# A change to a kernel

A Trainium2 kernel in raw Bass. Each change is traced through the code before it is run; then its result is given, and at the end why.

## The inputs

From the reference program:

~~~python
D_MODEL = 2048
BATCH = 1
SEQ = 256
DEPTH = 1
DEC_BATCH = 8
DEC_SEQ = 8
PAST_LEN = 1024
PAGE_SIZE = 128
HEAD_DIM = 64
A_HEADS = 16
A_PATTERNS = ((128, 1), (512, 4), (2048, 16))
A_WIN = max(w for w, _ in A_PATTERNS)
B_HEADS = 16
B_KV_HEADS = 2
B_GROUP = B_HEADS // B_KV_HEADS
B_WIN = 128
A_WIDTH = A_HEADS * HEAD_DIM
B_WIDTH = B_HEADS * HEAD_DIM
B_KV_WIDTH = B_KV_HEADS * HEAD_DIM
MIX_WIDTH = A_WIDTH + B_WIDTH
IN_WIDTH = 3 * A_WIDTH + B_WIDTH + 2 * B_KV_WIDTH
ATTN_SCALE = HEAD_DIM ** -0.5
N_BUCKETS = 32
MAX_EXACT = N_BUCKETS // 2
MAX_DISTANCE = A_WIN
MEM_LEN = 256
MEM_HEADS = 4
MEM_HEAD_DIM = 128
MEM_WIDTH = MEM_HEADS * MEM_HEAD_DIM
PEER_HEADS = 8
PEER_NKEYS = 128
PEER_EXPERTS = PEER_NKEYS * PEER_NKEYS
PEER_DKEY = 256
PEER_TOPK = 16
TOKEN_BLOCK = 128
BLK = 128
EPS = 1e-6
kernel_name = "hybrid_dilated_swa_peer_decoder_step"
~~~

The reference program's inputs, by name, type and shape:

~~~text
x_prompt: float32 [1, 256, 2048]
x_sample: float32 [8, 8, 2048]
cache_a_k: float32 [1, 8, 1024, 16, 64]
cache_a_v: float32 [1, 8, 1024, 16, 64]
cache_b_k: float32 [1, 8, 128, 2, 64]
cache_b_v: float32 [1, 8, 128, 2, 64]
cache_mem_k: float32 [1, 8, 256, 4, 128]
cache_mem_v: float32 [1, 8, 256, 4, 128]
mem_prompt: float32 [1, 256, 2048]
ln_mix: float32 [1, 2048]
w_in: float32 [1, 2048, 4352]
ln_a_out: float32 [1, 1024]
ln_b_out: float32 [1, 1024]
w_out: float32 [1, 2048, 2048]
b_sinks: float32 [1, 16]
rel_bias: float32 [32, 32]
ln_cross: float32 [1, 2048]
ln_mem: float32 [1, 2048]
w_cq: float32 [1, 2048, 512]
w_ckv: float32 [1, 2048, 1024]
w_co: float32 [1, 512, 2048]
ln_ffn: float32 [1, 2048]
w_pq: float32 [1, 2048, 2048]
sub_keys_1: float32 [1, 128, 128]
sub_keys_2: float32 [1, 128, 128]
expert_u: float32 [1, 16384, 2048]
expert_v: float32 [1, 16384, 2048]
ln_final: float32 [2048]
~~~

## The kernel

This version passes the check below. Parts that the changes do not touch are left out, as marked.

~~~python
import math
from contextlib import ExitStack
import numpy as np
import concourse.bass as bass
from concourse import mybir
F32 = mybir.dt.float32
U32 = mybir.dt.uint32
ALU = mybir.AluOpType
ACT = mybir.ActivationFunctionType
AX_X = mybir.AxisListType.X
P = 128
D = 2048
KT = D // P
NP_TOK, NS_TOK = 256, 64
NT = NP_TOK + NS_TOK
REQ, QPR = 8, 8
# ... lines 17 to 23 left out
T_QA, T_KA, T_QB, T_KB, T_VA, T_VB, T_IN = 0, 8, 16, 24, 25, 33, 34
VW = 9 * P
USED = 768
FIRST = 256
NEWK = NS_TOK
SW = NEWK + USED
WIN = 15 * QPR
C_IN, C_OUT, C_CQ, C_CO, C_PQ = 8, 42, 58, 62, 66
WR_N = 4
PH, PK, NKEY = 8, 16, 128
SLOTS = PH * PK
# ... lines 35 to 56 left out
def pair_in_buffer(p):
    if p < OF_THREE:
        return p - 2
    return -1 if p == OF_THREE else p - 3
# ... lines 61 to 66 stand in the diff
         + tiles_of("out", 1, 0, 9) + tiles_of("pq", 0, 4, 8) + tiles_of("out", 1, 9, 16) + tiles_of("pq", 0, 8, 10)
         + tiles_of("cq", 1, 0, 4) + tiles_of("pq", 0, 10, 14) + tiles_of("co", 1, 0, 16) + tiles_of("pq", 0, 14, 16)
         + tiles_of("pq", 1, 0, 16))
DONE = {tile: W_OUT + i + 1 for i, tile in enumerate(TILES)}
def weights_of(tile):
    stage, g, f = tile
    return stage, g, f // 4 if stage == "co" else f
STREAM = list(dict.fromkeys(weights_of(tile) for tile in TILES))
POS = {chunk: C_OUT + i for i, chunk in enumerate(STREAM)}
FREED = {weights_of(tile): DONE[tile] for tile in TILES}
# ... lines 77 to 85 stand in the diff
W_END = W_OUT + len(TILES)
W_U, W_V = W_END, W_END + NCH
GROUPS = [(0, 0, 1), (0, 1, 1), (0, 2, 2), (0, 4, 2), (0, 6, 2), (2, 0, 2), (2, 2, 2), (1, 0, 2), (1, 2, 2), (1, 4, 2), (1, 6, 2)]
OF_FIRST, OF_SAMPLE = 5, 7
# ... lines 90 to 99 left out
def build(nc, d):
    with ExitStack() as ctx:
        def sem(name):
            return ctx.enter_context(nc.semaphore(name))
# ... lines 104 to 107 left out
        WR = region("WR", WR_N * D)
        HT = region("HT", KT * NT)
        BIG = region("BIG", NCH * DENSE + (URING + 2) * D)
        OT = BIG[:, 0:KT * NT]
        QK = BIG[:, 5120:16000]
        VT_flat = BIG[:, 16000:19456]
        KV = BIG[:, 19456:19456 + 8 * SW + 6 * 1024]
# ... lines 115 to 129 left out
        mem_x = QK[:, 0:KT * MEM]
        mem_h = QK[:, KT * MEM:2 * KT * MEM]
# ... lines 132 to 140 left out
        def norm_room(at, n):
            sq_g = BIG[:, at:at + 4 * n].rearrange("p (r t) -> p r t", r=4)
            acc_g = BIG[:, at + 4 * n:at + 6 * n].rearrange("p (r t) -> p r t", r=2)
            return sq_g, acc_g, BIG[:, at + 6 * n:at + 8 * n], BIG[:, at + 8 * n:at + 10 * n]
        sq2, acc2, rms2, rs2 = zip(norm_room(16832, P), norm_room(18112, REST))
        sq_own = [BIG[:, 32256 + k * P:32384 + k * P] if k < 4 else HT[:, 1392 + k * P:1520 + k * P] for k in range(KT)]
        sq_rest = [BIG[:, 24576 + k * REST:24576 + (k + 1) * REST] for k in range(KT)]
# ... lines 148 to 158 stand in the diff
        probsT_p = VTF[:, 1536:2304].rearrange("p (s c) -> p s c", s=2)
        bias_sa, bias_sb = HT[:, 0:USED + WIN], HT[:, 888:888 + P + WIN]
        head_mask = HT[:, 1136:1392]
        qpad_a = [HT[:, 1392 + i * 256:1648 + i * 256] for i in range(2)]
# ... lines 163 to 165 left out
        kr = [KV[:, j * SW:(j + 1) * SW] for j in range(8)]
# ... lines 167 to 177 left out
        probsT_c = [BIG[:, at:at + 512].rearrange("p (b c) -> p b c", b=2) for at in (16000, 10240)]
# ... lines 179 to 183 left out
        vm = [[BIG[:, at:at + 1024] for at in ats] for ats in ((4096, 13440, 22528, 23552), (6656, 14784, 4096, 13440))]
        qp_first = [BIG[:, at + f % 8 * P:at + (f % 8 + 1) * P] for at, lo in ((6656, 0), (16832, 8)) for f in range(lo, lo + 8)]
# ... lines 186 to 199 left out
        pos = tk[:, 896:1024].bitcast(U32).rearrange("p (h k) -> p h k", h=PH)
# ... lines 201 to 231 left out
        big = ctx.enter_context(nc.psum_tensor("big", [P, 2048], F32))[:, :]
        bank = [half[:, i * 512:(i + 1) * 512] for half in (low, big) for i in range(4)]
        GROUP, CROSS, FFN = 0, 1, 2
        def tile_out(stage, g, f):
            if g == FIRST_TILE:
                at = f % 2 if stage == "pq" else (5, 6, 0)[(f - 6) % 3] if stage == "co" and f >= 6 else 5 + f % 2
            else:
                at = (2, 3, 7)[f % 3] if stage in ("out", "co") else 2 + f % 2
            return bank[at][:, 0:WIDTH[g]]
# ... lines 241 to 250 left out
        s_const, s_x, s_tab = sem("consts_in"), sem("x_in"), sem("tables_in")
        s_memx = [sem(f"mem_in{i}") for i in range(4)]
        s_mask, s_kb, s_vb = sem("mask_in"), sem("kb_in"), sem("vb_in")
        s_w = [sem(f"chunk_in{i}") for i in range(WR_N)]
        s_used = sem("chunk_used")
        s_eps = sem("eps_set")
        s_sq, s_sqadd, s_ss = sem("squares"), sem("squares_added"), sem("square_sums")
        s_facc, s_fxg = sem("final_squares_added"), sem("final_x_times_gain")
        s_rms, s_rs, s_h = sem("rms"), sem("inv_rms"), sem("normed")
        s_ev = sem("evacuated")
# ... lines 261 to 266 stand in the diff
        s_T, s_Tev, s_O, s_Oev = sem("p_turned"), sem("p_turned_kept"), sem("p_out"), sem("p_out_kept")
        s_kr = [sem(f"keys_in{j}") for j in range(8)]
        s_vr = [sem(f"values_in{j}") for j in range(6)]
        s_krused, s_vrused = sem("keys_used"), sem("values_used")
        s_newk = sem("new_keys")
# ... lines 272 to 312 left out
        def chunk_wait(eng, c):
            eng.wait_ge(s_w[c % WR_N], 16 * (c // WR_N + 1))
        def stream_wait(eng, pos):
            eng.wait_ge(s_w[slot_at(pos)], arrivals(pos))
            return slot_at(pos) * D
# ... lines 318 to 321 left out
        KEPT = {v: i + 1 for i, v in enumerate((0, 1, 2, 3, 5, 4, 6, 7, 9, 8))}
# ... lines 323 to 331 left out
        def _(sp):
# ... lines 333 to 335 left out
            def first_chunk(c):
                sp.dma_start(WR[:, c * D:(c + 1) * D], d["wall"][c]).then_inc(s_w[c], 16)
# ... lines 338 to 342 left out
            for c in range(1, WR_N):
                first_chunk(c)
            sp.dma_start(XT[:, :], d["xT"]).then_inc(s_x, 16)
            sp.dma_start(tab[:, 0:n_tab], d["tables"]).then_inc(s_tab, 16)
            for c in range(WR_N, C_IN):
                sp.wait_ge(s_used, c - WR_N + 1)
                sp.dma_start(WR[:, (c % WR_N) * D:(c % WR_N + 1) * D], d["wall"][c]).then_inc(s_w[c % WR_N], 16)
            with sp.Fori(0, 8) as i:
                for r in range(WR_N):
                    sp.wait_ge(s_used, i * WR_N + (C_IN + r - WR_N + 1))
                    sp.dma_start(WR[:, r * D:(r + 1) * D], d["wall"][bass.ds(i * WR_N + (C_IN + r), 1)].rearrange("o p w -> (o p) w")).then_inc(s_w[r], 16)
                    for name in ("ka", "va"):
                        src = d[name + "_flat"][bass.ds(i * WR_N + r, 1)].rearrange("o p w -> (o p) w")
                        dst = d[name + "_out"][bass.ds(i * WR_N + r, 1)].rearrange("o p w -> (o p) w")
                        sp.dma_start(dst, src).then_inc(s_copy, 16)
# ... lines 358 to 363 stand in the diff
            sp.wait_ge(s_vtev, 9)
            sp.dma_start(d["v_new"], VT_flat[:, 0:2 * VW]).then_inc(s_attout, 16)
            sp.dma_start(d["v_new_s"], VT_flat[0:NS_TOK, 2 * VW:3 * VW]).then_inc(s_attout, 16)
# ... lines 367 to 375 left out
            for chunk in STREAM:
                pos, (stage, g, f) = POS[chunk], chunk
                before = pos - WR_N
                if before == POS["pq", 0, 1]:
                    sp.wait_ge(s_used, FREED["pq", 0, 1])
                    mem_values(0, 1, 4)
                if before == POS["cq", 1, 0]:
                    sp.wait_ge(s_used, FREED["out", 1, 15])
# ... lines 384 to 395 left out
                if before < C_OUT:
                    sp.wait_ge(s_max, (4, 8, HEADS, HEADS)[pos - C_OUT])
                else:
                    sp.wait_ge(s_used, FREED[STREAM[before - C_OUT]])
                slot = slot_at(pos)
                sp.dma_start(WR[:, slot * D:(slot + 1) * D], d["wall"][IN_WALL[stage] + f]).then_inc(s_w[slot], 16)
            def table_chunk(table, first, i, r):
                slot = slot_at(C_END + r)
                sp.wait_ge(s_used, i * WR_N + (first + r - WR_N + 1))
                row = bass.ds(i * WR_N + r, 1) if not isinstance(i, int) else slice(i * WR_N + r, i * WR_N + r + 1)
                sp.dma_start(WR[:, slot * D:(slot + 1) * D], d[table][row].rearrange("o p w -> (o p) w")).then_inc(s_w[slot], 16)
            with sp.Fori(0, NCH // WR_N) as i:
                for r in range(WR_N):
                    table_chunk("uT", W_U, i, r)
            for r in range(WR_N):
                table_chunk("vC", W_V, 0, r)
            with sp.Fori(1, NCH // WR_N) as i:
                for r in range(0, WR_N, 2):
# ... lines 414 to 424 left out
        def _(pool):
# ... lines 426 to 430 left out
            for j in KEY_ORDER:
                pool.dma_start(kr[j][:, NEWK:SW], d["kaT"][0, j, :, FIRST:PAST]).then_inc(s_kr[j], 16)
            pool.wait_ge(s_used, W_OUT)
# ... lines 434 to 437 left out
            pool.wait_ge(s_newk, 8)
# ... lines 439 to 442 left out
            for n in range(1, REQ + 1):
                if n < REQ:
                    for at, j in enumerate(KEY_ORDER):
                        pool.wait_ge(s_krused, 8 * (n - 1) + at + 1)
                        pool.dma_start(kr[j][:, NEWK:SW], d["kaT"][n, j, :, FIRST:PAST]).then_inc(s_kr[j], 16)
# ... lines 448 to 451 left out
            for n in range(ROWS):
                if n < SLOTS:
                    c = next(c for c, (t, h, k) in enumerate(GROUPS) if t == 0 and h <= n // PK < h + k)
# ... lines 455 to 467 left out
        def _(act):
# ... lines 469 to 481 left out
            def roots(which, width):
# ... lines 483 to 485 left out
                nc.scalar.activation(rms[:, 0:width], bank[2][:, 0:width], ACT.Sqrt, bias=eps, scale=1.0 / D).then_inc(s_rms, 1)
# ... lines 487 to 500 left out
            def root(g, u):
# ... lines 502 to 505 left out
                nc.scalar.activation(rms2[g][:, 0:parts * n], sum_out(g, u), ACT.Sqrt, bias=eps, scale=float(parts) / D).then_inc(s_grms[g], 1)
            act.wait_ge(s_eps, 1)
            squares("mem", mem_x, MEM)
            roots("mem", MEM)
            act.wait_ge(s_memcol, 1)
            nc.scalar.activation(mem_rms_col, bank[3][:, 0:4], ACT.Sqrt, bias=eps, scale=1.0 / D).then_inc(s_memrc, 1)
# ... lines 512 to 517 stand in the diff
                nc.scalar.activation(mem_v[:, n * 512:(n + 1) * 512], bank[4 + n], ACT.Copy, scale=mem_rs_col[:, 2 * n:2 * n + 1]).then_inc(s_memev, 1)
            act.wait_ge(s_memev, 6)
            act.dma_start(d["mk_out"], mem_kT).then_inc(s_memout, 16)
            act.dma_start(d["mv_out"], mem_v).then_inc(s_memout, 16)
            for n in range(9):
# ... lines 523 to 527 left out
                nc.scalar.activation(VT[0:m, t, q * 512:q * 512 + w], bank[3 + n % 2][0:m, 0:w], ACT.Copy).then_inc(s_vtev, 1)
            def exp_p(p):
                parts, b = probs_p(p), 16 * (p % 2)
                act.wait_ge(s_max, p + 1)
                for s in range(2):
                    for q in range(2):
                        c = b + 2 * s + q
                        ins = nc.scalar.activation(parts[q][:, s], parts[q][:, s], ACT.Exp, bias=stat[:, c:c + 1], scale=1.0, accum_out=stat[:, c + 4:c + 5])
                if p >= 8:
                    for s in range(2):
                        c, h = b + 2 * s, p % 8 + 8 * s
                        ins = nc.scalar.activation(stat[:, c + 8:c + 10], stat[:, c:c + 2], ACT.Exp, bias=sink_prompt[:, h:h + 1], scale=1.0)
                ins.then_inc(s_exp, 1)
            def turned_p(p):
                for s in range(2):
# ... lines 543 to 545 left out
                    nc.scalar.activation(probsT_p[:, s, :], bank[s][:, 0:384], ACT.Copy).then_inc(s_Tev, 1)
# ... lines 547 to 557 left out
            def exp_c(v):
# ... lines 559 to 562 left out
                nc.scalar.activation(probs_c[:, nb, :], score_out(v), ACT.Exp, bias=stat[:, 64 + nb:65 + nb], scale=MEM_SCALE, accum_out=stat[:, 66 + nb:67 + nb]).then_inc(s_cexp, 1)
            def turned_c(v):
# ... lines 565 to 569 left out
                nc.scalar.activation(probsT_of(v), turn_out(v), ACT.Copy).then_inc(s_cTev, 1)
            for n in range(REQ):
                b = 16 + 8 * (n % 2)
                act.wait_ge(s_smax, 2 * n + 1)
                nc.scalar.activation(s_a, s_a, ACT.Exp, bias=stat[:, b:b + 1], scale=1.0, accum_out=stat[:, b + 2:b + 3]).then_inc(s_sexp, 1)
                act.wait_ge(s_smax, 2 * n + 2)
                nc.scalar.activation(s_b, s_b, ACT.Exp, bias=stat[:, b + 1:b + 2], scale=1.0, accum_out=stat[:, b + 3:b + 4])
                nc.scalar.activation(stat[:, b + 4:b + 5], stat[:, b + 1:b + 2], ACT.Exp, bias=sink_sample, scale=1.0).then_inc(s_sexp, 1)
# ... lines 578 to 584 left out
                nc.scalar.activation(pT_a[0:NEWK, 0:P], bank[2][0:NEWK, 0:P], ACT.Copy)
                nc.scalar.activation(pT_a[:, P:384], bank[2][:, P:384], ACT.Copy).then_inc(s_sTev, 1)
                act.wait_ge(s_sT, 3 * n + 2)
                nc.scalar.activation(pT_a[:, 384:896], bank[3][:, 0:512], ACT.Copy).then_inc(s_sTev, 1)
                act.wait_ge(s_sT, 3 * n + 3)
                nc.scalar.activation(pT_b[:, 0:P], bank[7][:, 256:384], ACT.Copy)
                nc.scalar.activation(pT_b[0:NEWK, P:2 * P], bank[7][0:NEWK, 384:512], ACT.Copy).then_inc(s_sTev, 1)
# ... lines 592 to 607 left out
            def keep_query(g, f):
                act.wait_ge(s_used, DONE["pq", g, f])
                src = tile_out("pq", g, f)
                if g == FIRST_TILE:
                    nc.scalar.activation(qp_first[f], src, ACT.Copy).then_inc(s_pev[0], 1)
                else:
                    nc.scalar.activation(qp[:, f, :], src[:, 0:P], ACT.Copy)
                    nc.scalar.activation(qs[:, f // 2 % (PH // 2), f % 2, f // PH, :], src[:, P:REST], ACT.Copy).then_inc(s_pev[1], 1)
            def keep_scores(c):
                t, h, n = GROUPS[c]
                act.wait_ge(s_sc, c + 1)
                nc.scalar.activation(sc[t][:, h * 256:(h + n) * 256], key_bank(c)[:, 0:256 * n], ACT.Copy).then_inc(s_scev, 1)
            def keep_rows(i, to, src):
                act.wait_ge(s_xt, i)
                nc.scalar.activation(to, src, ACT.Copy).then_inc(s_ht, 1)
# ... lines 623 to 642 left out
            for it in range(7):
# ... lines 644 to 647 left out
                if 4 + it - 2 in V_REQ:
                    r = V_REQ.index(4 + it - 2)
                    act.wait_ge(s_cV, r + 1)
                    nc.scalar.activation(o_req, bank[5], ACT.Copy).then_inc(s_cVev, 1)
# ... lines 652 to 666 left out
            def dense_gelu(lo, hi):
                with act.Fori(lo // UB, hi // UB) as i:
                    for r in range(UB):
                        act.wait_ge(s_used, i * UB + (W_U + r + 1))
# ... lines 671 to 680 left out
            def weigh_hots(g):
                act.wait_ge(s_hot, g + 1)
                for j in range(4):
                    x = hot[0][g % 2][:, j]
                    nc.scalar.activation(x, x, ACT.Copy, scale=turned[2][:, 4 * g + j:4 * g + j + 1]).then_inc(s_weighed, 1)
            weigh_hots(0)
            weigh_hots(1)
            for c in range(MAP_LO, NCH):
                for g in maps_of(c):
# ... lines 690 to 693 left out
                    nc.scalar.activation(C_by[:, c:NCH, 4 * g:4 * g + 4], src, ACT.Copy).then_inc(s_gcp, 1)
                act.wait_ge(s_used, W_U + c + 1)
# ... lines 696 to 705 left out
            act.wait_ge(s_used, W_V)
            act.dma_start(g_row, d["fin_row"].partition_broadcast(P)).then_inc(s_grow, 16)
            with act.Fori(1, NCH // WR_N) as i:
                for r in range(1, WR_N, 2):
                    slot = slot_at(C_END + r)
                    act.wait_ge(s_used, i * WR_N + (W_V + r - WR_N + 1))
                    act.dma_start(WR[:, slot * D:(slot + 1) * D], d["vC"][bass.ds(i * WR_N + r, 1)].rearrange("o p w -> (o p) w")).then_inc(s_w[slot], 16)
# ... lines 713 to 715 left out
            nc.scalar.activation(stat[:, 43:44], stat[:, 40:41], ACT.Sqrt, bias=eps, scale=1.0 / D).then_inc(s_yrms, 1)
            for i in range(PAIRS):
# ... lines 718 to 720 left out
                for z in range(2):
                    ins = nc.scalar.activation(x_gain[:, k + z, :], XT_by[:, k + z, P:NT], ACT.Copy, scale=G_FIN[:, k + z:k + z + 1])
                ins.then_inc(s_fxg, 1)
            act.wait_ge(s_fss, 1)
            nc.scalar.activation(rms_f, final_sum, ACT.Sqrt, bias=eps, scale=1.0 / D).then_inc(s_frms, 1)
        @block.vector
        def _(dve):
# ... lines 728 to 765 left out
            def group_norm(g, u, k):
                x, gain = ((OT, G_AB), (XT, G_CROSS), (XT, G_FFN))[u]
                at = WIDTH[g] if u == GROUP and k >= 8 else 0
                out = h_own[k] if u == CROSS and g == FIRST_TILE else (OT if u == GROUP else HT)[:, k * NT:(k + 1) * NT][:, COLS[g]]
                nc.vector.scalar_tensor_tensor(out=out, in0=x[:, k * NT:(k + 1) * NT][:, COLS[g]],
                                               scalar=gain[:, k:k + 1], in1=rs2[g][:, at:at + WIDTH[g]], op0=ALU.mult, op1=ALU.mult).then_inc(s_gh[g], 1)
            def add_to_stream(g, u, k):
                stage = "out" if u == CROSS else "co"
                dve.wait_ge(s_used, DONE[stage, g, k])
# ... lines 775 to 788 left out
            for n in range(4):
                dve.wait_ge(s_used, n + 1)
                nc.vector.tensor_tensor(mem_kT[:, n * MEM:(n + 1) * MEM], bank[n % 2][:, 0:MEM], mem_rs, ALU.mult).then_inc(s_memev, 1)
            norm("mix", XT, G_MIX, HT, NT)
            dve.wait_ge(s_used, W_IN)
            with dve.Fori(0, 8) as i:
                for r in range(4):
                    dve.wait_ge(s_used, i * 4 + (W_IN + r + 1))
                    nc.vector.tensor_scalar(QK[:, bass.ds(i * (4 * NT) + r * NT, NT)], bank[r % 2][:, 0:NT], 1.0, None, ALU.mult).then_inc(s_ev, 1)
            for f in (T_IN - 2, T_IN - 1):
# ... lines 799 to 818 stand in the diff
                ndv[0] += 1
                ins.then_inc(s_dv, 1)
                return ndv[0]
            def by_block(a):
                return a.rearrange("p (s q) -> p s q", s=2)
            def step_p(p):
                now, last = p < HEADS, p >= 1
                b, bl = 16 * (p % 2), 16 * ((p + 1) % 2)
                if now:
                    wide, narrow = probs_p(p)
# ... lines 829 to 835 stand in the diff
                    sc_p = big[:, (p % 2) * 1024:(p % 2 + 1) * 1024].rearrange("p (s c) -> p s c", s=2)
                    m1 = mark(nc.vector.scalar_tensor_tensor(out=wide, in0=sc_p[:, :, 0:256], scalar=SCALE, in1=bias, op0=ALU.mult, op1=ALU.add))
                    m2 = mark(nc.vector.scalar_tensor_tensor(out=narrow, in0=sc_p[:, :, 256:384], scalar=SCALE, in1=bias[:, :, 128:256], op0=ALU.mult, op1=ALU.add))
# ... lines 839 to 853 left out
                if now:
                    dve.wait_ge(s_dv, m4)
                    mx = stat[:, b:b + 4]
                    if p >= 8:
                        sink = minus_sink[:, p % 8:p % 8 + 9:8].unsqueeze(2).broadcast_to([P, 2, 2])
# ... lines 859 to 867 left out
            def out_p(p):
                dve.wait_ge(s_O, p + 1)
                nc.vector.tensor_copy(OT[:, p * NT:p * NT + NP_TOK], bank[2 + p % 2][:, 0:256]).then_inc(s_Oev, 1)
# ... lines 871 to 876 left out
            def pads(n):
# ... lines 878 to 881 left out
                t0 = NP_TOK + QPR * n
                src_a = QK[:, T_QA * NT:T_KA * NT].rearrange("p (j t) -> p j t", t=NT)
                src_b = QK[:, T_QB * NT:T_KB * NT].rearrange("p (j t) -> p j t", t=NT)
                for s in range(2):
                    rows = slice(64 * s, 64 * s + 64)
                    pa = qpad_a[n % 2][rows, :].rearrange("p (j c) -> p j c", c=32)[:, :, QPR * s:QPR * s + QPR]
                    nc.vector.tensor_copy(pa, src_a[rows, :, t0:t0 + QPR]).then_inc(s_qpad, 1)
                    pb = qpad_b[n % 2][rows, 64 * s:64 * s + 64].rearrange("p (j q) -> p j q", q=QPR)
                    nc.vector.tensor_copy(pb, src_b[rows, :, t0:t0 + QPR]).then_inc(s_qpad, 1)
            def softmax_s(n):
# ... lines 892 to 896 left out
                nc.vector.scalar_tensor_tensor(out=s_a[:, 0:NEWK], in0=bank[0][:, 0:NEWK], scalar=SCALE, in1=bias_sa[:, USED + w0:USED + w0 + NEWK], op0=ALU.mult, op1=ALU.add)
                nc.vector.scalar_tensor_tensor(out=s_a[:, NEWK:320], in0=bank[0][:, NEWK:320], scalar=SCALE, in1=bias_sa[:, 0:FIRST], op0=ALU.mult, op1=ALU.add)
                link(nc.vector.scalar_tensor_tensor(out=s_a[:, 320:SW], in0=bank[1], scalar=SCALE, in1=bias_sa[:, FIRST:USED], op0=ALU.mult, op1=ALU.add))
# ... lines 900 to 903 left out
                nc.vector.scalar_tensor_tensor(out=s_b[:, 0:P], in0=bank[0][:, 320:320 + P], scalar=SCALE, in1=bias_sb[:, 0:P], op0=ALU.mult, op1=ALU.add)
                link(nc.vector.scalar_tensor_tensor(out=s_b[:, P:P + NEWK], in0=bank[0][:, 320 + P:512], scalar=SCALE, in1=bias_sb[:, P + w0:P + w0 + NEWK], op0=ALU.mult, op1=ALU.add))
                link(nc.vector.tensor_reduce(stat[:, 53:54], s_b, AX_X, ALU.max))
                nc.vector.tensor_scalar(stat[:, b + 1:b + 2], stat[:, 53:54], sink_sample, -1.0, ALU.max, ALU.mult).then_inc(s_smax, 1)
            def pair_s(n):
# ... lines 909 to 918 left out
                for s in range(2):
                    rows = slice(64 * s, 64 * s + 64)
# ... lines 921 to 939 left out
            def keep_cross_query(g, f):
                dve.wait_ge(s_used, DONE["cq", g, f])
# ... lines 942 to 1055 left out
            def sums_of(c):
# ... lines 1057 to 1062 left out
                nc.vector.tensor_tensor(gexp[t][:, hs], best[:, hs], best[:, hs, 0:1].broadcast_to([P, n, PK]), ALU.subtract).then_inc(s_gx, 1)
                e = slice(h * PK, (h + n) * PK)
                at = [slice(z * SLOTS + h * PK, z * SLOTS + (h + n) * PK) for z in range(2)]
# ... lines 1066 to 1070 left out
            def experts_of(c):
# ... lines 1072 to 1074 left out
                at = [slice(z * SLOTS + h * PK, z * SLOTS + (h + n) * PK) for z in range(2)]
                oh = sc[t][:, mine].rearrange("p (s i) -> p s i", i=PK)
# ... lines 1077 to 1084 left out
            def weigh(t):
# ... lines 1086 to 1089 left out
                nc.vector.tensor_tensor(gate[t].rearrange("p (h k) -> p h k", h=n), gexp[t], stat[:, 68:68 + n].unsqueeze(2).broadcast_to([P, n, PK]), ALU.mult).then_inc(s_gates, 1)
# ... lines 1091 to 1166 left out
            nc.vector.tensor_copy(h_few.rearrange("p (k h t) -> p k h t", k=KT, h=PH), HT_by[:, :, P:P + FEW].unsqueeze(2).broadcast_to([P, KT, PH, FEW])).then_inc(s_rep, 1)
# ... lines 1168 to 1254 left out
            for q in range(4):
                x = XT_by[:, 4 * q:4 * q + 4, P:NT]
                nc.vector.tensor_tensor(x, x_gain[:, 4 * q:4 * q + 4, :], rs_f.unsqueeze(1).broadcast_to([P, 4, REST]), ALU.mult).then_inc(s_y, 1)
        @block.tensor
        def _(pe):
            def mm(out, lhsT, rhs, start=True, stop=True):
                return nc.tensor.matmul(out, lhsT, rhs, start=start, stop=stop, skip_group_check=True)
            def norm(which, width):
# ... lines 1263 to 1266 left out
                mm(bank[2][:, 0:width], ones, acc[0][:, 0:width]).then_inc(s_ss, 1)
            def group_sum(g, u):
                pe.wait_ge(s_gadd[g], 16 * u)
                mm(sum_out(g, u), ones, acc2[g][:, 0]).then_inc(s_gss[g], 1)
            def own_group_sum(g):
                out, sq_g, n = sum_out(g, GROUP), (sq_own, sq_rest)[g], WIDTH[g]
                for k in range(KT):
                    pe.wait_ge(s_gsq[g], k + 1)
                    ins = mm(out[:, k // 8 * n:(k // 8 + 1) * n], ones, sq_g[k], start=(k % 8 == 0), stop=(k % 8 == 7))
                ins.then_inc(s_gss[g], 1)
            pe.wait_ge(s_const, 16)
            for c in range(4):
                chunk_wait(pe, c)
                if c >= 2:
                    pe.wait_ge(s_memev, c - 1)
                w = WR[:, c * D:(c + 1) * D]
                for k in range(KT):
                    if c == 0:
                        pe.wait_ge(s_h, k + 1)
                    ins = mm(bank[c % 2][:, 0:MEM], w[:, k * P:(k + 1) * P], mem_h[:, k * MEM:(k + 1) * MEM], start=(k == 0), stop=(k == KT - 1))
                ins.then_inc(s_used, 1)
                if c == 0:
                    norm("mem", MEM)
                    for t in range(2):
                        ins = mm(bank[3][:, 2 * t:2 * t + 2], acc[0][:, t * P:(t + 1) * P], ones[:, 0:2])
                    ins.then_inc(s_memcol, 1)
            for c in range(4, 8):
                chunk_wait(pe, c)
                w = WR[:, (c - 4) * D:(c - 3) * D]
                for t in range(2):
                    for q in range(4):
                        k = 4 * (c - 4) + q
                        ins = mm(bank[4 + t], mem_h[:, k * MEM + t * P:k * MEM + (t + 1) * P], w[:, q * 512:(q + 1) * 512], start=(k == 0), stop=(k == KT - 1))
# ... lines 1300 to 1305 stand in the diff
                        pe.wait_ge(s_h, normed + k + 1)
                    ins = mm(bank[b][:, 0:NT], WR[:, slot * D + k * P:slot * D + (k + 1) * P], x[:, k * NT:(k + 1) * NT], start=(k == 0), stop=(k == KT - 1))
                return ins
            def tile(slot, x, b, arrived, free, normed=None):
                pe.wait_ge(s_w[slot], arrived)
                if free is not None:
                    pe.wait_ge(s_ev, free)
                project(slot, x, b, normed).then_inc(s_used, 1)
            pe.wait_ge(s_memev, 4)
            for f in range(4):
                tile(f, HT, f % 2, 16 * 3, f - 1 if f >= 2 else None, None if f else 16)
            with pe.Fori(1, 8) as i:
                for r in range(4):
# ... lines 1319 to 1326 stand in the diff
                if n >= 2:
                    pe.wait_ge(s_vtev, n - 1)
                nf = 4 if q < 2 else 1
                for f in range(nf):
# ... lines 1331 to 1352 stand in the diff
                qt = QK[:, ((T_QB if p >= 8 else T_QA) + p % 8) * NT:][:, 0:NP_TOK]
                kt = QK[:, (T_KB if p >= 8 else T_KA + p) * NT:][:, 0:NP_TOK]
                for lo, hi, q in ((0, 256, P), (256, 384, 0)):
                    for s in range(2):
                        rows = slice(64 * s, 64 * s + 64)
                        ins = mm(bank[4 + 2 * (p % 2) + s][:, lo:hi], qt[rows, q:q + P], kt[rows, 0:hi - lo])
# ... lines 1359 to 1368 left out
            def values_p(p):
# ... lines 1370 to 1372 left out
                for lo, t, b, start, stop in ((128, 0, 0, True, False), (128, 1, 1, False, True), (0, 0, 2, True, True)):
                    for s in range(2):
                        c = (2 * p + s) * DH if p < 8 else 1024 + 64 * s
                        ins = mm(bank[2 + p % 2][64 * s:64 * s + 64, lo:lo + P], VT[:, t, c:c + DH], probsT_p[:, s, b * P:(b + 1) * P], start=start, stop=stop)
# ... lines 1377 to 1385 left out
            pe.wait_ge(s_newk, 8)
# ... lines 1387 to 1389 left out
            def scores_s(n):
# ... lines 1391 to 1393 left out
                for half in range(2):
                    for j in KEY_ORDER[4 * half:4 * half + 4]:
                        pe.wait_ge(s_kr[j], 16 * (n + 1))
                        w = qpad_a[n % 2][:, 32 * j - 16 * half:32 * j - 16 * half + 32]
                        mm(bank[0][16 * (j - half):16 * (j - half) + 32, 0:320], w, kr[j][:, 0:320], start=(half == 0), stop=(half == 1))
                    for j in KEY_ORDER[4 * half:4 * half + 4]:
                        w = qpad_a[n % 2][:, 32 * j - 16 * half:32 * j - 16 * half + 32]
                        mm(bank[1][16 * (j - half):16 * (j - half) + 32, :], w, kr[j][:, 320:SW], start=(half == 0), stop=(half == 1)).then_inc(s_krused, 1)
                mm(bank[0][:, 320:320 + P], qpad_b[n % 2], kbT[:, n, :])
                mm(bank[0][:, 320 + P:512], qpad_b[n % 2], QK[:, T_KB * NT + NP_TOK:T_VA * NT]).then_inc(s_sS, 1)
            def turn_s(n):
                pe.wait_ge(s_sexp, 2 * n + 1)
                for b, (a, w) in enumerate(((0, 64), (64, 128), (192, 128), (320, 128), (448, 128), (576, 128), (704, 128))):
# ... lines 1407 to 1414 left out
                nc.tensor.transpose(bank[7][0:NEWK, 384:512], s_b[:, P:P + NEWK], ident).then_inc(s_sT, 1)
            def values_s(n):
# ... lines 1417 to 1421 left out
                for b in range(7):
                    if b:
                        pe.wait_ge(s_vr[b - 1], 16 * (n + 1))
                    for g in range(4):
                        v = VT[:, 2, g * 256:(g + 1) * 256] if b == 0 else vr[b - 1][:, g * 256:(g + 1) * 256]
                        ins = mm(bank[4][32 * g:32 * g + 32, 0:256], pT_a[:, b * P + 32 * g:b * P + 32 * g + 32], v, start=(b == 0), stop=(b == 6))
# ... lines 1428 to 1431 left out
                mm(bank[7][:, 0:P], pT_b[:, P:2 * P], VT[:, 2, 1024:VW], start=False, stop=True).then_inc(s_sO, 1)
# ... lines 1433 to 1439 left out
            def wide(stage, g, f, x, normed):
                at = arrived(stage, g, f)
# ... lines 1442 to 1446 left out
                ins.then_inc(s_used, 1)
# ... lines 1448 to 1457 left out
            def co_tile(g, f):
# ... lines 1459 to 1464 left out
                at = arrived("co", g, f) + f % 4 * 512
                for k in range(4):
                    ins = mm(tile_out("co", g, f), WR[:, at + k * P:at + (k + 1) * P], oc[g][:, k, :], start=(k == 0), stop=(k == 3))
                ins.then_inc(s_used, 1)
# ... lines 1469 to 1474 left out
            def scores_c(v):
# ... lines 1476 to 1488 left out
                else:
                    h = HEAD_OF[v]
                    q = qc[0][:, h, :] if v < V_REQ[0] else qc[1][:, h, 0:P]
                    mm(o, q, km_p[:, h * MEM:(h + 1) * MEM]).then_inc(s_cS, 1)
# ... lines 1493 to 1652 left out
            for r in range(UB):
# ... lines 1654 to 1658 left out
                ins.then_inc(s_used, 1)
            def u_chunks(lo, hi):
                with pe.Fori(lo // UB, hi // UB) as i:
                    for r in range(UB):
                        pe.wait_ge(s_w[slot_of(r)], i * 16 + arrivals(C_END + r))
# ... lines 1664 to 1666 left out
                        ins.then_inc(s_used, 1)
# ... lines 1668 to 1678 left out
            def gate_maps(g):
# ... lines 1680 to 1683 left out
                for j in range(4):
                    pe.wait_ge(s_weighed, 4 * g + j + 1)
                    mm(bank[4 + g % 4][:, j * P:(j + 1) * P], hot[1][g % 2][:, j], hot[0][g % 2][:, j]).then_inc(s_gm, 1)
            done = 0
            for c in range(MAP_LO, NCH):
# ... lines 1689 to 1691 left out
                for k in range(KT):
                    ins = dense_u(r, k)
                    if k == KT - 1:
                        ins.then_inc(s_used, 1)
# ... lines 1696 to 1698 left out
            def dense_v(r, c, first=False):
# ... lines 1700 to 1704 left out
                ins.then_inc(s_used, 1)
            def v_chunks(lo, hi):
                with pe.Fori(lo // WR_N, hi // WR_N) as i:
                    for r in range(WR_N):
                        pe.wait_ge(s_w[slot_of(r)], i * 16 + arrivals(C_END + NCH + r))
# ... lines 1710 to 1715 left out
            v_chunks(WR_N, MAP_LO)
# ... lines 1717 to 1719 left out
            for k in range(KT):
                mm(v_all[k][:, 0:FEW], h_few[:, k * P:(k + 1) * P], pick, start=False, stop=True)
            v_chunks(FEW_OUT, NCH - WR_N)
            for c in range(NCH - WR_N, NCH - 2):
                stream_wait(pe, C_END + NCH + c)
                dense_v(c % WR_N, c * DENSE)
            for c in (NCH - 2, NCH - 1):
                stream_wait(pe, C_END + NCH + c)
            for k in LAST_ORDER:
                for c in (NCH - 2, NCH - 1):
                    at = slot_of(c % WR_N) * D + k * P
                    ins = mm(v_all[k][:, FEW:REST], WR[:, at:at + P], C[:, c * DENSE:(c + 1) * DENSE], start=False, stop=(c == NCH - 1))
# ... lines 1732 to 1734 left out
            for z in range(2):
                mm(final_sum, ones, sq_acc[:, z, :], start=(z == 0), stop=False)
            pe.wait_ge(s_fsq, PAIRS)
            for z in range(2):
                ins = mm(final_sum, ones, sq_f[:, KT - 2 + z, :], start=False, stop=(z == 1))
            ins.then_inc(s_fss, 1)
def bucket(dist):
    dist = np.maximum(np.asarray(dist), 0)
    ratio = np.log(np.maximum(dist, 1) / 16) / math.log(2048 / 16)
    large = np.minimum(16 + (ratio * 16).astype(np.int32), 31)
    return np.where(dist < 16, dist, large).astype(np.int32)
def one_hot(dist, mixer, masked=None):
    dist = np.asarray(dist)
    out = np.zeros((32,) + dist.shape, np.float32)
    b = bucket(dist)
    assert b.max() < 30
    np.put_along_axis(out, b[None], 1.0, axis=0)
    held_a = (dist <= 128).astype(int) + ((dist % 4 == 0) & (dist <= 512)) + (dist % 16 == 0)
    for row, held in ((30, held_a), (31, (dist <= 128).astype(int))):
        if mixer in (row, None):
            seen = (dist >= 0) & (held > 0)
            if masked is not None:
                seen &= ~masked
            out[row] = np.where(seen, np.log(np.maximum(held, 1)), NEG)
    return out
def kernel(**inputs):
    import concourse.bacc as bacc
    from concourse.bass_utils import run_bass_kernel_spmd
    x = {k: np.asarray(v) for k, v in inputs.items()}
    f32 = np.float32
    def tiles(a):
        return a.T.reshape(-1, P, a.shape[0]).transpose(1, 0, 2).reshape(P, -1)
    pair = np.arange(1024).reshape(2, 8, 64).transpose(1, 0, 2).ravel()
    at = np.arange(512).reshape(32, 2, 8)
    key_order = np.concatenate([at[:, 1].ravel(), at[:, 0].ravel(), np.arange(512, PAST)])
    def chunks(w):
        return w.reshape(-1, P, w.shape[1] // P, P).transpose(2, 1, 0, 3).reshape(w.shape[1] // P, P, -1)
    w_in = x["w_in"][0]
    a = 1024
    w_in = np.concatenate([w_in[:, :2 * a], w_in[:, 3 * a:4 * a][:, pair],
                           w_in[:, 4 * a:4 * a + P], w_in[:, 2 * a:3 * a], w_in[:, 4 * a + P:]], axis=1)
    rows = np.concatenate([np.arange(a), a + pair])
    w_ckv = x["w_ckv"][0]
    wall = np.concatenate([
        chunks(w_ckv[:, :512]),
        w_ckv[:, 512:].reshape(4, 4, P, 512).transpose(0, 2, 1, 3).reshape(4, P, D),
        chunks(w_in), chunks(x["w_out"][0][rows]), chunks(x["w_cq"][0]),
        chunks(x["w_co"][0]).reshape(4, 4, P, 512).transpose(0, 2, 1, 3).reshape(4, P, D),
        chunks(x["w_pq"][0])])
    def gain(g):
        return g.reshape(KT, P).T
    gains = [gain(x["ln_mix"][0]), gain(x["ln_mem"][0]), gain(x["ln_cross"][0]), gain(x["ln_ffn"][0]),
             gain(np.concatenate([x["ln_a_out"][0], x["ln_b_out"][0]])[rows]), gain(x["ln_final"])]
    sinks = x["b_sinks"][0]
    consts = np.concatenate([
        np.eye(P, dtype=f32), np.ones((P, P), f32), *gains, np.broadcast_to(sinks, (P, HEADS)),
# ... lines 1791 to 1803 stand in the diff
    for t in range(2):
        for g in range(4):
            q = 4 * t + g
            rb_s[g, :30, :, t, :, q] = rel[:30].reshape(30, 2, HEADS)
            rb_s[g, 30, 0, t, :, q] = 1
            rb_s[g, 31, 1, t, :, q] = 1
# ... lines 1810 to 1816 stand in the diff
    va = np.ascontiguousarray(x["cache_a_v"][0].reshape(REQ, PAST, 1024)[:, key_order])
    tokens = np.concatenate([x["x_prompt"][0], x["x_sample"].reshape(NS_TOK, D)])
    arrays = {
        "xT": tiles(tokens), "memT": tiles(x["mem_prompt"][0]), "consts": consts, "tables": tables,
        "head_mask": head_mask, "wall": wall, "fin_row": x["ln_final"],
        "kaT": ka, "va": va,
        "kbT": x["cache_b_k"][0].reshape(REQ, P, P).transpose(2, 0, 1).reshape(P, -1),
        "vb": x["cache_b_v"][0].reshape(REQ, P, P).transpose(1, 0, 2).reshape(P, -1),
        "kmT": x["cache_mem_k"][0].transpose(0, 3, 2, 1).reshape(REQ, P, 1024),
        "vm": x["cache_mem_v"][0].reshape(REQ, 2, P, 512).transpose(0, 2, 1, 3).reshape(REQ, P, 1024),
        "expert_u": x["expert_u"][0], "expert_v": x["expert_v"][0],
        "uT": x["expert_u"][0].reshape(NKEY, NKEY, KT, P).transpose(0, 3, 2, 1).reshape(NKEY, P, D),
    }
    arrays = {k: np.ascontiguousarray(v) for k, v in arrays.items()}
    outs = {
        "y_first": (P, D), "y_rest": (P, KT * REST), "ka_out": (32, 256, 1024), "va_out": (32, 256, 1024), "kaT_new": (P, 8 * NT), "kbT_new": (P, NT),
        "v_new": (P, 2 * VW), "v_new_s": (NS_TOK, VW), "kb_out": (P, REQ * P), "vb_out": (P, REQ * P),
        "mk_out": (P, 1024), "mv_out": (P, 1024),
    }
# ... lines 1836 to 1841 stand in the diff
    build(nc, d)
    o = run_bass_kernel_spmd(nc, [arrays], core_ids=[0]).results[0]
    y = np.concatenate([o["y_first"], o["y_rest"].reshape(P, KT, REST).transpose(2, 1, 0).reshape(REST, D)])
    k_new = o["kaT_new"].reshape(P, 8, NT).transpose(2, 1, 0).reshape(NT, HEADS, DH)
    kb_new = o["kbT_new"].T.reshape(NT, 2, DH)
    v_new = np.concatenate([o["v_new"].reshape(P, 2, VW).transpose(1, 0, 2).reshape(NP_TOK, VW), o["v_new_s"]])
    va_new, vb_new = v_new[:, :1024].reshape(NT, HEADS, DH), v_new[:, 1024:].reshape(NT, 2, DH)
    back = np.argsort(key_order)
    ka_old = o["ka_out"].reshape(REQ, 1024, PAST).transpose(0, 2, 1)[:, back].reshape(REQ, PAST, HEADS, DH)
    va_old = o["va_out"].reshape(REQ, PAST, HEADS, DH)[:, back]
    kb_old = o["kb_out"].reshape(P, REQ, P).transpose(1, 2, 0).reshape(REQ, P, 2, DH)
    vb_old = o["vb_out"].reshape(P, REQ, P).transpose(1, 0, 2).reshape(REQ, P, 2, DH)
    def sampled(old, new, drop):
        return np.concatenate([old[:, drop:], new[NP_TOK:].reshape(REQ, QPR, *new.shape[1:])], axis=1)[None]
    mk = o["mk_out"].reshape(P, MEM_HEADS, MEM).transpose(2, 1, 0)[None, None]
    mv = o["mv_out"].reshape(P, 2, MEM_HEADS, MEM_DH).transpose(1, 0, 2, 3).reshape(MEM, MEM_HEADS, MEM_DH)[None, None]
    return tuple(np.ascontiguousarray(r) for r in (
        y[None, :NP_TOK], y[NP_TOK:].reshape(REQ, QPR, D),
        k_new[None, None, :NP_TOK], va_new[None, None, :NP_TOK], kb_new[None, None, NP_TOK - P:NP_TOK], vb_new[None, None, NP_TOK - P:NP_TOK],
        mk, mv,
        sampled(ka_old, k_new, 0), sampled(va_old, va_new, 0), sampled(kb_old, kb_new, QPR), sampled(vb_old, vb_new, QPR)))
~~~

## The check

Each version is built for the chip and then run in the instruction-level simulator with its race detector on. The run must end, and the outputs must be finite and agree with the reference within bounds. A version can fail by a data race, a semaphore race, a deadlock, NaN or inf, wrong values, a read of memory that it has not written, or a refusal by the build. The simulator fills memory that was never written with NaN and refuses most reads of bytes that still belong to an earlier tile.

## Change 1, to the kernel above

~~~diff
--- before.py
+++ after.py
@@ -61,6 +61,8 @@
 FIRST_TILE, THE_REST = 0, 1
 COLS = (slice(0, P), slice(P, NT))
 WIDTH = (P, REST)
+BIAS_U = 383
+BIAS_ROW = 32 * BIAS_U + 1
 def tiles_of(stage, g, lo, hi):
     return [(stage, g, f) for f in range(lo, hi)]
 TILES = (tiles_of("out", 0, 0, 16) + tiles_of("cq", 0, 0, 4) + tiles_of("co", 0, 0, 16) + tiles_of("pq", 0, 0, 4)
@@ -77,9 +79,11 @@
 IN_WALL = {"out": C_OUT, "cq": C_CQ, "co": C_CO, "pq": C_PQ}
 C_END = C_OUT + len(STREAM)
 def slot_at(pos):
-    return (pos - C_OUT) % WR_N
+    return (pos - C_OUT + 2) % WR_N
 def arrivals(pos):
-    return 16 * ((C_OUT + WR_N - 1 - slot_at(pos)) // WR_N + (pos - C_OUT) // WR_N + 1)
+    return 16 * ((C_OUT + WR_N - 1 - slot_at(pos)) // WR_N + (pos - C_OUT) // WR_N + 2)
+def bias_arrival(b):
+    return arrivals(C_OUT + b) - 16
 OUT_WITH = {0: ((0, 1), (2,), (3, 4)), 1: ((5,), (6, 7), (8, 9)), 2: ((10,), (11, 12), (13, 14)), 3: ((15,), (), ())}
 def out_with(n):
     return OUT_WITH[n] if n in OUT_WITH else ((), (), ())
@@ -148,11 +152,15 @@
         h_own = [QK[:, (T_QA if k < 8 else T_QB - 8) * NT + k * NT:][:, 0:P] for k in range(KT)]
         bias_p = WR[:, 0:32 * 256].rearrange("p (h c) -> p h c", h=32)
         tab = OT
-        n_tab = 128 + 380 + 4 * 128 + 2 * (USED + WIN + P + WIN)
-        rb_p, oh_p = tab[:, 0:128], tab[:, 128:508]
-        rb_s = tab[:, 508:1020].rearrange("p (g t c) -> p g t c", g=2, t=2)
-        oh_sa = tab[:, 1020:1020 + 2 * (USED + WIN)].rearrange("p (t u) -> p t u", t=2)
-        oh_sb = tab[:, 1020 + 2 * (USED + WIN):n_tab].rearrange("p (t u) -> p t u", t=2)
+        n_tab = 4 * 128 + 2 * (USED + WIN + P + WIN) + 32 + BIAS_U
+        rb_s = tab[:, 0:512].rearrange("p (g t c) -> p g t c", g=2, t=2)
+        oh_sa = tab[:, 512:512 + 2 * (USED + WIN)].rearrange("p (t u) -> p t u", t=2)
+        oh_sb = tab[:, 512 + 2 * (USED + WIN):n_tab - 32 - BIAS_U].rearrange("p (t u) -> p t u", t=2)
+        rb_p, oh_p = tab[0:32, n_tab - 32 - BIAS_U:n_tab - BIAS_U], tab[0:32, n_tab - BIAS_U:n_tab]
+        by_distance = tab[0:32, n_tab:n_tab + BIAS_U]
+        def bias_block(b):
+            at = (b + 2) % 4 * 8
+            return bias_p[:, at:at + 8, :]
         VTF = QK[:, T_VA * NT:T_IN * NT]
         probs_two = VTF[:, 0:1536].rearrange("p (b s c) -> p b s c", b=2, s=2)
         q_pairs = [QK[:, (T_QA + 2 * i) * NT:(T_QA + 2 * i + 2) * NT].rearrange("p (s t) -> p s t", s=2) for i in range(2)]
@@ -261,6 +269,7 @@
         s_memout, s_memev = sem("mem_out"), sem("mem_kept")
         s_memcol, s_memrc, s_memrs = sem("mem_sum_columns"), sem("mem_rms_columns"), sem("mem_inverses")
         s_bias, s_biasev = sem("bias_ready"), sem("bias_kept")
+        s_brows = sem("bias_rows_out")
         s_vt, s_vtev = sem("values_turned"), sem("values_kept")
         s_padz = sem("rows_zero")
         s_S, s_max, s_exp, s_nrm = sem("p_scores"), sem("p_max"), sem("p_exp"), sem("p_normed")
@@ -358,6 +367,10 @@
             for c in (C_OUT - 2, C_OUT - 1):
                 sp.wait_ge(s_used, c - WR_N + 1)
                 sp.dma_start(WR[:, (c % WR_N) * D:(c % WR_N + 1) * D], d["wall"][c]).then_inc(s_w[c % WR_N], 16)
+            sp.wait_ge(s_brows, 16)
+            for b in range(4):
+                sp.wait_ge(s_used, C_OUT - 3 + b)
+                sp.dma_start(bias_block(b), d["bias_by_query"][:, b * 8 * BIAS_U:(b + 1) * 8 * BIAS_U].rearrange("p (h u) -> p h u", h=8)[:, :, 0:256]).then_inc(s_w[(b + 2) % WR_N], 16)
             sp.wait_ge(s_ev, T_IN)
             sp.dma_start(d["kaT_new"], QK[:, T_KA * NT:T_QB * NT]).then_inc(s_attout, 16)
             sp.dma_start(d["kbT_new"], QK[:, T_KB * NT:T_VA * NT]).then_inc(s_attout, 16)
@@ -512,6 +525,10 @@
             act.wait_ge(s_x, 16)
             squares("mix", XT, NT)
             roots("mix", NT)
+            act.wait_ge(s_bias, 1)
+            nc.scalar.activation(by_distance, bank[6][0:32, 0:BIAS_U], ACT.Copy).then_inc(s_biasev, 1)
+            act.wait_ge(s_biasev, 1)
+            act.dma_start(d["bias_rows"], by_distance.unsqueeze(1).broadcast_to([32, P, BIAS_U])).then_inc(s_brows, 16)
             for n in range(2):
                 act.wait_ge(s_used, W_IN)
                 act.wait_ge(s_memrs, 2)
@@ -799,20 +816,17 @@
                 dve.wait_ge(s_used, W_IN + f + 1)
                 nc.vector.tensor_scalar(QK[:, f * NT:(f + 1) * NT], bank[f % 2][:, 0:NT], 1.0, None, ALU.mult).then_inc(s_ev, 1)
             dve.wait_ge(s_ev, T_IN)
-            for n in range(16):
-                dve.wait_ge(s_bias, n + 1)
-                nc.vector.tensor_copy(bias_p[:, :, n * 16:(n + 1) * 16], bank[6 + n % 2].rearrange("p (c h) -> p h c", h=32)).then_inc(s_biasev, 1)
-            dve.wait_ge(s_bias, 17)
+            dve.wait_ge(s_bias, 2)
             nc.vector.tensor_copy(bias_sa[:, 0:512], bank[6]).then_inc(s_biasev, 1)
-            dve.wait_ge(s_bias, 18)
+            dve.wait_ge(s_bias, 3)
             nc.vector.tensor_copy(bias_sa[:, 512:USED + WIN], bank[7][:, 0:USED + WIN - 512]).then_inc(s_biasev, 1)
-            dve.wait_ge(s_bias, 19)
-            nc.vector.tensor_copy(bias_sb, bank[6][:, 0:P + WIN]).then_inc(s_biasev, 1)
+            dve.wait_ge(s_bias, 4)
+            nc.vector.tensor_copy(bias_sb, bank[5][:, 0:P + WIN]).then_inc(s_biasev, 1)
+            for j in range(8):
+                nc.vector.tensor_copy(kr[j][:, 0:NEWK], QK[:, (T_KA + j) * NT + NP_TOK:(T_KA + j + 1) * NT]).then_inc(s_newk, 1)
             dve.wait_ge(s_vtev, 9)
             nc.vector.memset(VT[NS_TOK:P, 2, :], 0.0).then_inc(s_padz, 1)
-            for j in range(8):
-                nc.vector.tensor_copy(kr[j][:, 0:NEWK], QK[:, (T_KA + j) * NT + NP_TOK:(T_KA + j + 1) * NT]).then_inc(s_newk, 1)
-            dve.wait_ge(s_biasev, 19)
+            dve.wait_ge(s_biasev, 4)
             t_max = stat[:, 56:60]
             minus_sink = stat[:, 32:48]
             def mark(ins):
@@ -829,7 +843,9 @@
                 if last:
                     wide_l, narrow_l = probs_p(p - 1)
                 if now:
-                    bias = bias_p[:, 2 * p:2 * p + 2, :] if p < 8 else bias_p[:, 8 + p:8 + p + 9:8, :]
+                    bias = bias_p[:, 16 + 2 * p:18 + 2 * p, :] if p < 8 else bias_p[:, p - 8:p + 1:8, :]
+                    for b in {0: (0,), 4: (1,), 8: (2, 3)}.get(p, ()):
+                        dve.wait_ge(s_w[(b + 2) % WR_N], bias_arrival(b))
                     if pair_in_buffer(p) >= 0:
                         dve.wait_ge(s_T, 2 * pair_in_buffer(p) + 2)
                     dve.wait_ge(s_S, p + 1)
@@ -1300,6 +1316,8 @@
                 ins.then_inc(s_used, 1)
                 if c == 5:
                     norm("mix", NT)
+                    pe.wait_ge(s_tab, 16)
+                    mm(bank[6][0:32, 0:BIAS_U], rb_p, oh_p).then_inc(s_bias, 1)
             def project(slot, x, b, normed=None):
                 for k in range(KT):
                     if normed is not None:
@@ -1319,8 +1337,14 @@
                     tile(r, HT, r % 2, i * 16 + 48, i * 4 + (r - 1))
             for f in (32, 33):
                 tile(f % 4, HT, f % 2, 16 * ((f + 8) // 4 + 1), f - 1)
+            pe.wait_ge(s_biasev, 1)
+            pe.wait_ge(s_memev, 6)
+            for n, (g, a, b, at) in enumerate(((0, 0, 512, 6), (0, 512, USED + WIN, 7), (1, 0, P + WIN, 5))):
+                oh = oh_sb if g else oh_sa
+                for t in range(2):
+                    ins = mm(bank[at][:, 0:b - a], rb_s[:, g, t, :], oh[:, t, a:b], start=(t == 0), stop=(t == 1))
+                ins.then_inc(s_bias, 1)
             pe.wait_ge(s_ev, T_IN)
-            pe.wait_ge(s_memev, 6)
             for n in range(9):
                 t, q = n // 3, n % 3
                 m = P if t < 2 else NS_TOK
@@ -1331,22 +1355,8 @@
                     src = QK[:, (T_VA + 4 * q + f) * NT + t * P:(T_VA + 4 * q + f) * NT + t * P + m]
                     ins = nc.tensor.transpose(bank[3 + n % 2][0:m, f * P:(f + 1) * P], src, ident)
                 ins.then_inc(s_vt, 1)
-            pe.wait_ge(s_tab, 16)
-            for n in range(16):
-                if n >= 2:
-                    pe.wait_ge(s_biasev, n - 1)
-                for q in range(4):
-                    c0 = 16 * n + 4 * q
-                    ins = mm(bank[6 + n % 2][:, q * 128:(q + 1) * 128], oh_p[:, 252 - c0:380 - c0], rb_p)
-                ins.then_inc(s_bias, 1)
-            for n, (g, a, b) in enumerate(((0, 0, 512), (0, 512, USED + WIN), (1, 0, P + WIN))):
-                pe.wait_ge(s_biasev, 15 + n)
-                oh = oh_sb if g else oh_sa
-                for t in range(2):
-                    ins = mm(bank[6 + n % 2][:, 0:b - a], rb_s[:, g, t, :], oh[:, t, a:b], start=(t == 0), stop=(t == 1))
-                ins.then_inc(s_bias, 1)
-            pe.wait_ge(s_biasev, 19)
             pe.wait_ge(s_vtev, 9)
+            pe.wait_ge(s_biasev, 4)
             def scores_p(p):
                 if p >= 2:
                     pe.wait_ge(s_max, p - 1)
@@ -1791,13 +1801,12 @@
         np.repeat(sinks, QPR)[:, None], np.broadcast_to(np.arange(NKEY, dtype=f32), (P, NKEY)),
         x["sub_keys_1"][0].T, x["sub_keys_2"][0].T], axis=1)
     rel = x["rel_bias"]
-    rb = np.zeros((4, 32, 4, 32), f32)
-    for g in range(4):
-        rb[g, :30, g] = rel[:30]
-        rb[g, 30, g, :16] = 1
-        rb[g, 31, g, 16:] = 1
-    j = np.arange(380)
-    oh_p = np.stack([one_hot(j - 124 - g, None) for g in range(4)])
+    rb = np.zeros((P, 32), f32)
+    rb[:30] = rel[:30]
+    rb[30, :16] = 1
+    rb[31, 16:] = 1
+    oh_p = np.zeros((P, BIAS_U), f32)
+    oh_p[:32] = one_hot(255 - np.arange(BIAS_U), None)
     rb_s = np.zeros((4, 32, 2, 2, HEADS, QPR), f32)
     oh_sa, oh_sb = np.zeros((4, 32, 2, USED + WIN), f32), np.zeros((4, 32, 2, P + WIN), f32)
     new = np.arange(WIN) - 7 * QPR
@@ -1810,7 +1819,7 @@
             own = (new < 0) | (new >= QPR)
             oh_sa[g, :, t] = np.concatenate([one_hot(PAST + q - key_order[FIRST:], 30), one_hot(q - new, 30, own)], axis=1)
             oh_sb[g, :, t] = np.concatenate([one_hot(P + q - np.arange(P), 31), one_hot(q - new, 31, own)], axis=1)
-    tables = np.concatenate([m.reshape(P, -1) for m in (rb, oh_p, rb_s, oh_sa, oh_sb)], axis=1)
+    tables = np.concatenate([m.reshape(P, -1) for m in (rb_s, oh_sa, oh_sb, rb, oh_p)], axis=1)
     head_mask = (np.arange(P)[:, None] // QPR % 4 == np.arange(256) // 64).astype(f32)
     ka = x["cache_a_k"][0][:, key_order].reshape(REQ, PAST, 1024)
     ka = np.ascontiguousarray(ka.transpose(0, 2, 1)).reshape(REQ, 8, P, PAST)
@@ -1836,6 +1845,9 @@
     nc = bacc.Bacc("TRN2", target_bir_lowering=False, num_devices=1)
     d = {k: nc.dram_tensor(k, v.shape, mybir.dt.from_np(v.dtype), kind="ExternalInput").ap() for k, v in arrays.items()}
     d |= {k: nc.dram_tensor(k, s, F32, kind="ExternalOutput").ap() for k, s in outs.items()}
+    rows = nc.dram_tensor("bias_scratch", (P * BIAS_ROW,), F32).ap()
+    d["bias_rows"] = rows.rearrange("(q w) -> q w", q=P)[:, 0:32 * BIAS_U].rearrange("q (h u) -> h q u", h=32)
+    d["bias_by_query"] = rows[P - 1:P - 1 + P * (BIAS_ROW - 1)].rearrange("(q w) -> q w", q=P)
     d["ka_flat"] = d["kaT"].rearrange("n j p u -> (n j p) u").rearrange("(c r) u -> c r u", c=32)
     d["va_flat"] = d["va"].rearrange("n t w -> (n t) w").rearrange("(c r) u -> c r u", c=32)
     d["vC"] = d["expert_v"].rearrange("(c p) w -> c p w", p=P)
~~~

### Trace

1. The diff in order.
   - Constants: BIAS_U = 383, BIAS_ROW = 32·383+1 = 12257.
   - `slot_at` is rotated by 2, `arrivals` gains one increment, and `bias_arrival` is new.
   - The `tab` layout in OT changes; `by_distance` and `bias_block` are new.
   - Semaphore `s_brows` is new.
   - SP: four DRAM-to-WR bias loads counted on `s_w`.
   - ACT: copies bank 6 to `by_distance` and sends it to DRAM.
   - DVE: sixteen bias copies go, `s_bias`/`s_biasev` counts shrink, and the `kr` copies move ahead of the `s_vtev` wait. `step_p` gets a new head index and `s_w` waits.
   - PE: an early bias matmul in bank 6, sample biases in banks 6, 7, 5, and the old block removed.
   - Host: new `rb`, `oh_p`, table order and DRAM scratch.

2. Slots. Projection chunks are 8..41, chunk c in slot c%4. Slots 0 and 1 each take 11 arrivals (last chunks 40, 41), giving 176. Slots 2 and 3 take 10 (last 38, 39), giving 160. `bias_block(b)` starts at head row (b+2)%4·8, and eight rows of 256 make 2048 = D, exactly one slot. Blocks 0, 1, 2, 3 land in slots 2, 3, 0, 1. The wait `s_used >= C_OUT - 3 + b` gives 39, 40, 41, 42. Chunk c raises `s_used` to c+1, so these free chunks 38, 39, 40, 41. Each load follows its slot's last reader.

3. Arrival counts. For pos 42 the slot is 2, and (45-2)//4 + 0 + 2 = 12, so `arrivals` = 192 and `bias_arrival(0)` = 176 = 160+16. Block 1: slot 3, 42//4 = 10, again 176. Block 2: slot 0, 45//4 = 11, 208 - 16 = 192 = 176+16. Block 3: slot 1, 44//4 = 11, 192. For a middle position 42+5: slot 3, 10+1+2 = 13 arrivals, being ten chunks, one bias, pos 43, pos 47. That is right. Can a later increment satisfy a bias wait? Pos 42 is issued only after `s_max >= 4`, which DVE raises after it has used block 0. No partial mix is possible, and only full multiples of 16 are waited for, which the Trainium skill's DMA page requires.

4. Reuse of the bias slots. For p<8, `bias_p[:, 16 + 2 * p:18 + 2 * p]` reads rows 16..23 at p=0..3 (slot 2) and 24..31 at p=4..7 (slot 3). For p>=8, `p - 8:p + 1:8` gives rows p-8 and p, at p=8 rows 0 and 8, at p=15 rows 7 and 15, in slots 0 and 1. The load waits at p = 0, 4, 8 cover blocks 0, 1, and 2 with 3. The stream overwrites at `s_max` 4, 8, 16, 16 for pos 42..45, slots 2, 3, 0, 1. Each matches the last pair using its slot.

5. DRAM skew. Row q is written at q·12257 + h·383 + u. The read address is 127 + q·12256 + h·383 + c, which equals q·12257 + h·383 + (127-q+c). For q=0, c=255 the index is 382; for q=127, c=0 it is 0. It stays inside the head's 383 entries. Is the one unwritten word per row, offset 12256, read? The greatest offset is 31·383+382 = 12255, so no. The second view ends at 127 + 128·12256 = 1568895, below the size 1568896.

6. Values. `one_hot(255 - u)` at u = 127-q+c gives distance 128+q-c. The old code had column 252-c0+q with distance minus 124+g, and c = c0+g: also 128+q-c. The narrow half at c = 128+c' gives q-c'. The matmul has stationary [32,32], moving [32,383], output [32,383]: heads on partitions, within one bank. `rb` rows 30 and 31 select the mixer halves as before. Packing order (rb_s, oh_sa, oh_sb, rb, oh_p) matches the slices: 512, 1776, 496, 32, 383, total 3199.

7. `by_distance` occupies OT columns 3199..3581, inside 5120, but 290 columns past the old table end at 3292. Does anything else live there then? The lines placing `mem_rs`, `sq`, `acc` are left out; the printed regions (QK from 5120, VT from 16000, KV from 19456) do not touch it. `out_p` later writes OT columns 3200.. at p=10, but DVE first waits on `s_w` bias arrivals, which follow `s_brows`, so the outgoing DMA has finished reading.

8. DMA ordering. `act.wait_ge(s_biasev, 1)` orders ACT's own copy before its DMA reads it, and `sp.wait_ge(s_brows, 16)` orders the DRAM write before the DRAM reads. The DMA page says same-queue placement is no ordering; a completion wait is present here. The source repeats through a step of 0, which that page permits; destinations are distinct. The partition dimension leads on each SBUF side.

9. PSUM. The early write goes to bank 6 while chunks 4..7 use banks 4 and 5, and the norm uses 2. ACT reads bank 6 after `s_bias` 1. PE rewrites it only after `s_biasev` 1. Bank 5 is last read by ACT's `mem_v`, closed by `s_memev` 6. Bank 7 is fresh. The value turns use 3 and 4, disjoint from DVE's 6, 7, 5. `scores_p` uses 4..7 after `s_vtev` 9 and `s_biasev` 4, so all evacuations are done.

10. `s_biasev` has two writers. DVE's increments need `s_bias` 2, issued only after PE passes `s_biasev` 1, so ACT alone can meet 1. The total is 1+3 = 4.

11. Deadlock. ACT's `s_bias` 1 needs PE after chunk 5 and `s_tab`; SP issues the tables before chunk 4. SP waits on `s_brows` only after chunks 40 and 41 have been issued, so PE can finish all projections. DVE's `s_bias` 2..4 needs PE past `s_memev` 6, made of DVE's four and ACT's two. ACT's two need chunk 7 and `s_memrs`. No cycle appears.

12. Moved `kr` copies. They read QK after `s_ev` T_IN and write columns 0:64, disjoint from Pool's NEWK:SW. DVE has passed `s_bias` 4, hence `s_memev` 6. They no longer imply `s_vtev` 9; Pool's lines after `s_newk` are left out, so that dependence cannot be followed. The VT memset keeps its own `s_vtev` wait. Tables are read after `s_tab`, and DVE's bias copies overwrite HT only after `s_ev` T_IN.

13. Weighing: `slot_of` is left out too; every printed use of `slot_at` follows the rotation. The riskiest new access is the bias load into WR, closed by `sp.wait_ge(s_used, C_OUT - 3 + b)` and DVE's `bias_arrival`. No printed line fails, so a pass is expected, with residual risk in the hidden room around `by_distance` and Pool's `s_newk` successor.

Verdict before the run: it passes the check (chance of passing: 80 in 100).

### Result

The version passed the check. It also gave the right result on a Trainium2 chip.

## Why change 1 passed

A near version failed with a data race:

~~~text
PsumBankConflict: PSUM bank conflict (core 0): PE WRITE(big) and the earlier Activation READ(big) both use PSUM bank 5, partitions 0-31, and nothing orders them: the earlier instruction is Activation instruction #39 and engine PE is only synchronized with Activation instructions through #36.
Prior Instruction I-2047 : ACT Activation wait:S[mem_inverses]>=2 out=[dt.float32@BIG_set+27648:[[32768, 128], [1, 512]]] in=[dt.float32@big_set+512:[[2048, 128], [1, 512]], 0, dt.float32@CST_set+808:[[840, 128], [1, 1]], 0] func=ActivationFunctionType.Copy  update:S[mem_kept]++1
[cut]
~~~

From that version to this one:

~~~diff
--- before.py
+++ after.py
@@ -1339,4 +1339,5 @@
                 tile(f % 4, HT, f % 2, 16 * ((f + 8) // 4 + 1), f - 1)
             pe.wait_ge(s_biasev, 1)
+            pe.wait_ge(s_memev, 6)
             for n, (g, a, b, at) in enumerate(((0, 0, 512, 6), (0, 512, USED + WIN, 7), (1, 0, P + WIN, 5))):
                 oh = oh_sb if g else oh_sa
@@ -1345,5 +1346,4 @@
                 ins.then_inc(s_bias, 1)
             pe.wait_ge(s_ev, T_IN)
-            pe.wait_ge(s_memev, 6)
             for n in range(9):
                 t, q = n // 3, n % 3
~~~

The sample-bias matmuls now run before the value turns and write `bank[5]` (third tuple, `(1, 0, P + WIN, 5)`). ACT reads that bank earlier in `nc.scalar.activation(mem_v[...], bank[4 + n], ACT.Copy, ...)` at n = 1. Those copies come after ACT's bias copy and its DMA issue, so `pe.wait_ge(s_biasev, 1)` says nothing about them. `pe.wait_ge(s_memev, 6)` does: DVE gives four increments for `mem_kT`, ACT two for `mem_v`, so 6 needs both copies finished.

The near version had that wait only after the three bias groups. Its message names a PE write and an earlier ACT read of bank 5; the printed prior instruction reads `big_set+512` and updates `S[mem_kept]`, which is the n = 1 copy. PE was synchronized with ACT only through #36, and the read is #39. The PE instruction's own line is cut; it is likely the `rb_s`/`oh_sb` matmul, the first printed write to bank 5 after `mem_v`.

The PSUM skill page gives the rule: two engines on one bank and quadrant must be ordered, reads included. The old kernel put these biases in banks 6 and 7, and waited for `s_memev` 6 before the value turns that preceded them.

The trace in hindsight. Step 9 decided it: "Bank 5 is last read by ACT's `mem_v`, closed by `s_memev` 6", the very line the near version misplaces. Step 13 ranked the WR bias load as riskiest instead; that is a ranking, and its two closing lines do hold. Recounted: arrivals 176 and 192, table width 3199, greatest row offset 12255 and last view end 1568895 all stand. Steps 7 and 12 rested on left-out lines, the room around `by_distance` and what Pool does after `s_newk`; the pass settles both for the simulator, and the chip run gave right results too.

To carry over. When work moves earlier on one engine's queue and takes a different PSUM bank, check that a completion wait for that bank's last reader on another engine stands before the first new write.
